# A change to a kernel

A Trainium2 kernel in raw Bass. Each change is traced through the code before it is run; then its result is given, and at the end why.

## The inputs

From the reference program:

~~~python
D_MODEL = 1024
BATCH = 1
SEQ = 512
DEPTH = 2
CHUNK = 64
Q_BLOCK = 128
D_MIX = D_MODEL
SSD_WIDTH = D_MIX // 2
SSD_HEAD_DIM = 64
SSD_HEADS = SSD_WIDTH // SSD_HEAD_DIM
SSD_GROUPS = 2
SSD_HPG = SSD_HEADS // SSD_GROUPS
SSD_STATE = 128
SSD_CONV = 4
SSD_CONV_DIM = SSD_WIDTH + 2 * SSD_GROUPS * SSD_STATE
SSD_IN = SSD_WIDTH + SSD_CONV_DIM + SSD_HEADS
FOX_WIDTH = D_MIX // 4
FOX_HEAD_DIM = 64
FOX_HEADS = FOX_WIDTH // FOX_HEAD_DIM
FOX_IN = 3 * FOX_WIDTH + FOX_HEADS
SCONV_WIDTH = D_MIX - SSD_WIDTH - FOX_WIDTH
SCONV_K = 3
SCONV_IN = 3 * SCONV_WIDTH
D_IN_PROJ = SSD_IN + FOX_IN + SCONV_IN
D_FF = 2816
ALPHA = (2 * DEPTH) ** 0.25
BETA = (8 * DEPTH) ** -0.25
LN_EPS = 1e-5
RMS_EPS = 1e-5
N_SUB = 3
_first_inputs = first_inputs
_narrow_inputs = first_inputs
GRID_W = 64
CTX_LEN = 256
N_MIXERS = 2
GQA_HEADS = 16
GQA_KV_HEADS = 4
GQA_GROUP = GQA_HEADS // GQA_KV_HEADS
GQA_HEAD_DIM = D_MODEL // GQA_HEADS
MLA_HEADS = 16
MLA_Q_RANK = (3 * D_MODEL) // 8
def setup_inputs(seed=0):
    out = dict(first_inputs(seed))
    for name, value in second_inputs(seed + 1).items():
        if name != "x":
            out[name + "_2"] = value
    return out
def setup_inputs(seed=0):
    import zlib
    import numpy as np
    out = dict(_drawn_inputs(seed))
    spreads = {}
    factors = {'fox_f_bias': 4.432,
     'ctx_2': 4.912,
     'gqa_q_norm_2': 8.0,
     'gqa_k_norm_2': 8.0,
     'mla_q_norm_2': 8.0,
     'mla_kv_norm_2': 8.0}
    for name, (base, spread) in spreads.items():
        noise = np.random.default_rng([zlib.crc32(name.encode()), seed]).standard_normal(out[name].shape)
        drawn = base * np.exp(spread * noise) if base else spread * noise
        out[name] = __import__('jax').numpy.asarray(drawn.astype(out[name].dtype))
    for name, factor in factors.items():
        out[name] = (out[name] * factor).astype(out[name].dtype)
    return out
~~~

## The kernel

This version passes the check below. Parts that the changes do not touch are left out, as marked.

~~~python
from contextlib import ExitStack
import concourse.bass as bass
from concourse import mybir
F32 = mybir.dt.float32
F32R = mybir.dt.float32r
ALU = mybir.AluOpType
ACT = mybir.ActivationFunctionType
AX_X = mybir.AxisListType.X
P = 128
D = 1024
DC = D // P
SEQ = 512
CTX = 256
KEYS = SEQ + CTX
HALF = 256
NT_OF = {"lat": SEQ, "ctx": CTX}
GROUPS = ((0, 1), (1, 2), (2, 4), (4, 6), (6, 8))
# ... lines 18 to 24 stand in the diff
RAW = 4
UNROLL = 4
ALPHA = float((2 * DEPTH) ** 0.25)
LN_EPS, RMS_EPS, NORM_EPS = 1e-5, 1e-5, 1e-6
SSD_H, SSD_P = 8, 64
FOX_H, HD = 4, 64
XBC, FQ, FK, Z, CG, XIN, BG = 0, 8, 10, 12, 16, 18, 20
# ... lines 32 to 34 left out
HEADS = 16
# ... lines 36 to 41 left out
EARLY = (1, 5, 7)
# ... lines 43 to 45 left out
    def __init__(self, name, n, tpu, kc, evac, out=P, streams=("lat",), src="h", row=0, dst=None):
        self.name, self.n, self.tpu, self.kc, self.evac, self.out = name, n, tpu, kc, evac, out
        self.streams, self.src, self.row, self.dst = streams, src, row, dst
        self.ada = []
        self.width = tpu * kc * out
        self.tiles = row if row else tpu
        self.events = 1 if evac == "gateup" else self.tiles
        self.nbuf = 4 if row or (self.tiles >= 2 and len(streams) == 1) else 2
        self.norm = None
        self.extra = 0
        self.gate = {}
# ... lines 57 to 59 left out
        self.lo, self.hi, self.m, self.u0, self.a0, self.p0 = lo, hi, m, u0, a0, p0
class Part:
    def __init__(self, st, c0, idx, nidx):
        self.st, self.c0, self.idx, self.nidx = st, c0, idx, nidx
        self.cs = slice(c0, c0 + HALF)
class Norm:
    def __init__(self, name, eps, m, streams=("lat",)):
# ... lines 67 to 72 stand in the diff
    def lin(*a, **k):
        s.append(("lin", Linear(*a, **k)))
    def norm(*a):
        s.append(("norm", Norm(*a)))
    def ffn(l, which):
        for g, nc in enumerate(FF_GROUPS):
# ... lines 79 to 85 stand in the diff
        lin(f"mix_x_{l}", NX // 2, 2, DC, "copy", dst="proj")
        lin(f"mix_dt_{l}", 1, 1, DC, "copy", out=SSD_H + FOX_H)
# ... lines 88 to 123 left out
def number(sched):
    units = tiles = events = 0
    ada = len(EARLY)
    parts = len(EARLY) * ada_parts(0)
    m, u0 = 0, len(DIRECT) + len(EARLY)
    unit_tiles = []
    last_bank = 0
    events = 4
    side = {"lat": 0, "ctx": 0}
    n_parts = n_normed = 0
    for j, item in enumerate(sched):
        if item[0] == "lin":
# ... lines 136 to 142 stand in the diff
        if item[0] in ("norm", "ctx_in"):
            nm = item[1]
            nm.prev = sched[j - 1][1] if j and item[0] == "norm" else None
            nm.next = sched[j + 1][1] if sched[j + 1:] else None
# ... lines 147 to 155 left out
    for item in sched:
        if item[0] in ("norm", "ctx_in"):
# ... lines 158 to 194 left out
        yield a, b, next((seg for seg in ln.ada if seg.lo + shift <= a < seg.hi + shift), None)
# ... lines 196 to 224 left out
def build(nc, t_in, out):
    sched = schedule()
    unit_tiles = number(sched)
    cols, n_params = param_table()
    with ExitStack() as ctx:
# ... lines 230 to 242 left out
        def sem(name):
            return ctx.enter_context(nc.semaphore(name))
# ... lines 245 to 252 left out
        ones = place("ones", [P, P], F32, after("ident"))
# ... lines 254 to 292 left out
        x_sum, m0, ssum, rstd = {}, {}, {}, {}
        free = after("hid_lo")
        for st in ("lat", "ctx"):
# ... lines 296 to 301 left out
        for before, item in zip(sched, sched[1:]):
# ... lines 303 to 327 left out
        csum = place("csum", [P, 4, SSD_H], F32, after("cbm"))
# ... lines 329 to 412 left out
        ps = ctx.enter_context(nc.psum_tensor("ps", [P, 8, SEQ], F32))
        B_SUM, B_SQ, B_ADA = (4, 6, 4), 5, 7
        B_FIRST = {"lat": 6, "ctx": 5}
        X = {"lat": x_lat, "ctx": x_ctx}
        H = {"lat": (h_hi, h_lo), "ctx": (hc_hi, hc_lo)}
        HID = {"lat": (hid2_hi, hid2_lo), "ctx": (hidc_hi, hidc_lo)}
        MODT = {"lat": mod_lat, "ctx": mod_ctx}
        AFF = {"lat": aff_lat, "ctx": aff_ctx}
        NT = NT_OF
# ... lines 422 to 437 left out
        def dest(ln, st, i):
            c0, n = COL0[st], NT[st]
            return {"proj": lambda: proj[:, at(i), :], "q": lambda: q_t[:, at(i), c0:c0 + n],
                    "k": lambda: k_t[:, at(i), c0:c0 + n]}[ln.dst]()
        def row_dest(ln, unit, t):
# ... lines 443 to 454 stand in the diff
        s_x = sem("ctx_loaded")
# ... lines 456 to 478 left out
        s_wlo = sem("weights_split")
# ... lines 480 to 483 left out
        s_tile = sem("tile_ready")
        s_part = sem("ada_partial_products")
        s_ada = sem("ada_unit_used")
        s_asum = sem("ada_unit_summed")
        s_keep = sem("ada_sums_kept")
        s_evac = sem("tile_evacuated")
        s_gate = sem("gate_activated")
# ... lines 491 to 495 left out
        s_cent = sem("ln_shifted")
# ... lines 497 to 503 stand in the diff
        s_sd = sem("ln_deviation")
# ... lines 505 to 510 left out
        s_hhi = sem("h_rounded")
# ... lines 512 to 518 stand in the diff
        m_ahd = sem("a_head_exp")
# ... lines 520 to 679 left out
        class Walk:
# ... lines 681 to 687 left out
            def norm_done(self, norm):
                assert norm.name != "in"
                ns = len(norm.streams)
                self.parts += len(norm.parts)
                if norm.name:
# ... lines 693 to 700 stand in the diff
        def affine(norm, st):
            b, p = MODT[st], norm.side[st]
            return b[:, p, DC:2 * DC], b[:, p, 0:DC], AFF[st][:, 0:DC], AFF[st][:, DC:2 * DC]
        NV = 5
        def in_vectors(p):
# ... lines 706 to 713 stand in the diff
            nxt = next((i for i in sched[j + 1:] if i[0] != "ctx_in"), None)
            return nxt[1] if nxt and nxt[0] == "lin" else None
# ... lines 716 to 721 left out
        def _(eng):
# ... lines 723 to 738 left out
            for j, item in enumerate(sched):
# ... lines 740 to 747 left out
                elif item[0] == "lin":
# ... lines 749 to 754 left out
                    for i in range(peel if ln.g0 else 0):
# ... lines 756 to 759 left out
                        eng.wait_ge(s_wlo, ln.g0 + i - 1)
# ... lines 761 to 905 left out
                    eng.tensor_scalar(sq_h["lat"][:, k, :], x_lat[:, k, :], g[:, k:k + 1], b[:, k:k + 1], ALU.mult, ALU.add)\
# ... lines 907 to 1042 left out
        def _(eng):
# ... lines 1044 to 1092 left out
                eng.activation(gate_t[:, pos % 2, 0:SEQ], ps[:, tile_bank(ln, 2 * pos, "lat"), :], ACT.Silu)\
# ... lines 1094 to 1134 left out
            def both_streams(ln, following):
                relu = ln.evac == "relu2"
                for i in range(2, ln.n + 2):
# ... lines 1138 to 1141 left out
                    if i < ln.n:
                        eng.wait_ge(s_tile, (i - 1) * ln.tiles + ln.t0)
# ... lines 1144 to 1150 left out
            def linear(ln, following):
                if len(ln.streams) > 1 and ln.n > 1:
                    return both_streams(ln, following)
                lag = min(2, ln.n)
                if ln.halved is not None:
                    third_unit(ln)
                for lo, hi, _ in runs(ln, 2, lag + (ln.halved is not None), ln.n):
                    for it, u, i in steps(eng, lo, hi):
                        eng.wait_ge(s_tile, (i - 2) * ln.tiles + (ln.t0 + ln.tiles))
                        round_weights(ln, i, it, lo + u)
                        evacuate(ln, i - 2, it, lo + u - 2)
                finish(ln, lag, following)
                if ln.evac in ("gateup", "relu2"):
                    w.hid += ln.n * ln.events
# ... lines 1165 to 1175 left out
            def first_mean(norm):
                for i, st in enumerate(norm.streams):
                    eng.wait_ge(s_m0, w.st + i + 1)
                    eng.activation(m0[st][:, :], ps[:, B_FIRST[st], 0:NT[st]], ACT.Copy, scale=1.0 / (4 * P))\
                       .then_inc(s_m0c, 1)
            def squares(norm, j):
# ... lines 1182 to 1199 stand in the diff
                eng.wait_ge(s_rstd, 4 * part.nidx + 3)
                eng.activation(r, r, ACT.Sqrt, bias=eps_t[:, e:e + 1]).then_inc(s_sd, 1)
            def modulated(norm, part, k0, k1):
                x, hi = X[part.st], H[part.st][0]
                g, b, _, _ = affine(norm, part.st)
                for k in range(k0, k1):
                    if norm.name:
                        eng.wait_ge(s_v, len(GROUPS) * part.nidx + GROUP_OF[k] + 1)
                    eng.activation(hi[:, k, part.cs], x[:, k, part.cs], ACT.Identity, bias=b[:, k:k + 1],
                                   scale=g[:, k:k + 1]).then_inc(s_nhi, 1)
            def final(norm, part, k0, k1):
                x = X[part.st]
                for k in range(k0, k1):
                    eng.wait_ge(s_v, len(GROUPS) * part.nidx + GROUP_OF[k] + 1)
# ... lines 1214 to 1233 left out
            def start(norm):
                g, b, _, _ = affine(norm, "lat")
# ... lines 1236 to 1246 left out
                eng.activation(rstd["lat"][:, :], ps[:, 5, :], ACT.Sqrt, bias=eps_t[:, 0:1]).then_inc(i_root, 1)
# ... lines 1248 to 1252 left out
            def linear_then_norm(ln):
                norm = ln.norm
# ... lines 1255 to 1271 stand in the diff
                eng.wait_ge(s_vec, w.vec + 3)
                modulated(norm, norm.parts[0], 0, DC)
                w.norm_done(norm)
            def mixer(mx):
                M, l, lp = w.mixer, mx.l, mx.p
                c0 = 24 * M
# ... lines 1278 to 1286 left out
                def silu(pr):
                    eng.wait_ge(m_conv, c0 + 6 * (pr + 1))
# ... lines 1289 to 1613 left out
        def _(eng):
            w = Walk()
            eng.wait_ge(s_const, N_CONST)
            def ada_sums(m, i, a, b):
# ... lines 1618 to 1623 left out
                mm.then_inc(s_asum, 1)
# ... lines 1625 to 1628 left out
            def first_mean(norm):
                for i, st in enumerate(norm.streams):
                    eng.wait_ge(s_xsum, w.xsum + 2 * len(norm.streams) + i + 1)
                    eng.matmul(ps[:, B_FIRST[st], 0:NT[st]], ones[:, :], x_sum[st][:, :], start=True, stop=True,
                               skip_group_check=True).then_inc(s_m0, 1)
# ... lines 1634 to 1640 stand in the diff
                if j:
# ... lines 1642 to 1657 stand in the diff
                def chunk_ready(n_st, k):
# ... lines 1659 to 1661 left out
                    elif ln.src == "hid":
                        eng.wait_ge(s_hid, w.hid - ln.kc + k + 1)
                    elif ln.name.startswith("mix_out"):
                        eng.wait_ge(s_hlo, w.h_chunks - DC + k + 1)
                def part_mm(u, q, part, k, bank):
                    hi, lo = chunk(ln, part.st, k)
                    slot, ws = (ln.g0 + u) % 2, slice((q * ln.kc + k) * P, (q * ln.kc + k + 1) * P)
                    return passes(ps[:, bank, part.cs], w_hi[:, slot, ws], w_lo[:, slot, ws], hi[:, part.cs],
                                  lo[:, part.cs], k == 0, k == ln.kc - 1)
                def after_norm(norm, before_it, closing):
# ... lines 1672 to 1686 stand in the diff
                            if k in [g[0] for g in GROUPS]:
                                eng.wait_ge(s_nlo, len(GROUPS) * p.idx + GROUP_OF[k] + 1)
                            pair(0, p, k)
# ... lines 1690 to 1703 stand in the diff
                        for k in range(DC) if wide > 1 else ():
                            pair(1, p, k, (1,))
                    return wide
                def third_tile(q):
                    if q == 0:
                        eng.wait_ge(s_wlo1, ln.halved + 1)
                    else:
                        eng.wait_ge(s_wlo, ln.g0 + 3)
                    if ln.evac == "copy" or ln.evac == "gateup" and q:
                        eng.wait_ge(s_evac, ln.e0 + (q + 1 if ln.evac == "copy" else 1))
                    else:
                        eng.wait_ge(s_gate, w.hid + q + 1)
                def main(u, i, first=False, third=False):
                    if third:
                        third_tile(0)
                    else:
                        eng.wait_ge(s_wlo, i + (ln.g0 + 1))
# ... lines 1721 to 1743 left out
                    else:
                        for q in range(ln.tpu):
# ... lines 1746 to 1751 left out
                            elif ln.evac != "gateup" and not (first and q < ln.nbuf):
                                eng.wait_ge(s_evac, i * ln.tpu + (ln.e0 + q - ln.nbuf + 1))
                            for st in ln.streams:
                                for k in range(ln.kc):
                                    hi, lo = chunk(ln, st, k)
                                    ws = slice((q * ln.kc + k) * P, (q * ln.kc + k + 1) * P)
                                    if first and q == 0:
                                        chunk_ready(ln.streams.index(st), k)
                                    mm = passes(ps[:, tile_bank(ln, tile, st), 0:NT[st]], w_hi[:, slot, ws],
# ... lines 1761 to 1767 stand in the diff
                        eng.wait_ge(s_evac, ln.e0 + m - ln.nbuf + 1)
                        for st in ln.streams:
                            for k in range(ln.kc):
# ... lines 1771 to 1797 stand in the diff
                        ada_sums(seg.m, i + (seg.u0 - seg.lo), i + a, (a + pos) % 2)
# ... lines 1799 to 1801 left out
                done = 1
                if ln.g0 == 0:
                    done = 2
                elif norm:
                    done = after_norm(norm, before_it, list(range(1, len(norm.parts))))
# ... lines 1807 to 1810 left out
                if before and before.ada:
                    ada_of(before, before.n - 2)
                    if ln.n > 1:
                        main(1, 1)
                        done = 2
# ... lines 1816 to 1818 left out
                else:
                    if ln.halved is not None:
                        main(2, 2, third=True)
                        ada_of(ln, 0)
                        done = 3
                    for lo, hi, seg in runs(ln, 2, done, ln.n):
                        for it, u, i in steps(eng, lo, hi):
                            main(lo + u, i)
                            if ln.g0 == 0 and lo + u == 7:
                                eng.wait_ge(s_late, 1)
                            ada(seg, lo + u - 2, i - 2)
                if ln.evac in ("gateup", "relu2"):
                    w.hid += ln.n * ln.events
            def start(ln):
# ... lines 1833 to 1842 left out
                def chunks(u, ks):
                    eng.wait_ge(s_wlo, u + 1)
# ... lines 1845 to 1853 left out
                for k in range(DC):
                    if k % 2 == 0:
                        eng.wait_ge(i_x[k // 2], 16)
                    mm = eng.matmul(ps[:, 4, :], inv_d[:, :], x_lat[:, k, :], start=k == 0, stop=k == DC - 1,
                                    skip_group_check=True)
# ... lines 1859 to 2057 left out
                def tile(ln, u, q):
                    j = ln.t0 - lq.t0 + 2 * u + q
                    slot = (ln.g0 + u) % 2
                    eng.wait_ge(s_wlo, ln.g0 + u + 1)
                    eng.wait_ge(s_evac, lq.e0 + j - 1)
                    for st in ln.streams:
                        hi, lo = operand(ln, st)
                        for k in range(DC):
                            ws = slice((q * DC + k) * P, (q * DC + k + 1) * P)
                            mm = passes(ps[:, tile_bank(ln, j, st), 0:NT[st]], w_hi[:, slot, ws], w_lo[:, slot, ws],
                                        hi[:, k, 0:NT[st]], lo[:, k, 0:NT[st]], k == 0, k == DC - 1)
                    mm.then_inc(s_tile, 1)
# ... lines 2070 to 2128 left out
                def tile(ln, u, q, banks):
                    for st, bank in zip(ln.streams, banks):
                        hi, lo = operand(ln, st)
                        for k in range(ln.kc):
                            mm = passes(ps[:, bank, 0:NT[st]], *weights(ln, u, q, k), hi[:, k, 0:NT[st]],
                                        lo[:, k, 0:NT[st]], k == 0, k == ln.kc - 1)
                    mm.then_inc(s_tile, 1)
# ... lines 2136 to 2315 left out
            for j, item in enumerate(sched):
# ... lines 2317 to 2321 left out
                elif item[0] == "lin":
                    ln = item[1]
                    norm = sched[j - 1][1] if sched[j - 1][0] == "norm" else None
                    before_it = side if norm and len(ln.streams) > len(norm.streams) else []
# ... lines 2326 to 2330 left out
                        mixer(MIX[w.mixer])
                    elif ln is lkv:
                        linear(ln, None, norm, before_it, first_only=True)
                        mla_projections()
                    elif ln not in CUSTOM:
                        linear(ln, sched[j - 1][1] if sched[j - 1][0] == "lin" else None, norm, before_it)
                    if norm:
                        w.norm_done(norm)
                    w.events = ln.e0 + ln.n * ln.events + ln.extra
                elif item[0] == "gqa":
# ... lines 2341 to 2344 left out
        def _(eng):
# ... lines 2346 to 2350 left out
            def split_weights(ln, i, it, pos):
                slot = (ln.g0 + pos) % 2
                eng.wait_ge(s_whi, i + (ln.g0 + 1))
                eng.tensor_tensor(w_lo[:, slot, 0:ln.width], raw[:, slot, 0:ln.width],
                                  w_hi[:, slot, 0:ln.width].bitcast(F32), ALU.subtract).then_inc(s_wlo, 1)
            def split_half(ln, h):
# ... lines 2357 to 2361 left out
                eng.tensor_tensor(w_lo[:, slot, c], raw[:, slot, c], w_hi[:, slot, c].bitcast(F32), ALU.subtract)\
                   .then_inc(s_wlo if h else s_wlo1, 1)
            def second_unit_half(ln, h):
# ... lines 2365 to 2369 left out
                eng.tensor_tensor(w_lo[:, slot, c], raw[:, slot, c], w_hi[:, slot, c].bitcast(F32), ALU.subtract)\
                   .then_inc(s_wlo if h else s_wlo2, 1)
# ... lines 2372 to 2393 left out
                eng.tensor_tensor(val_t[:, pos % 2, 0:SEQ], ps[:, tile_bank(ln, 2 * pos + 1, "lat"), :],
                                  gate_t[:, pos % 2, 0:SEQ], ALU.mult).then_inc(s_evac, 1)
# ... lines 2396 to 2477 left out
            def squared(ln, i, q):
                eng.wait_ge(s_gate, i * 2 + (w.hid + q + 1))
# ... lines 2480 to 2483 left out
            def split_hidden(ln, i, q):
                eng.wait_ge(s_hidhi, i * 2 + (w.hid + q + 1))
# ... lines 2486 to 2506 left out
            def x_ready(parts_behind=0):
                if w.parts:
                    eng.wait_ge(s_xa, DC * (w.parts - parts_behind))
                else:
                    eng.wait_ge(i_xa, DC)
            def first_gate():
                gate = mod_lat[:, sched[0][1].side["lat"], 2 * DC:3 * DC]
                eng.wait_ge(s_asum, len(EARLY) + 5)
                eng.tensor_tensor(gate, ps[:, B_ADA, 2 * DC:3 * DC], pc("ada_b_0", 2 * DC, DC), ALU.add).then_inc(s_late, 1)
                eng.wait_ge(s_late, 1)
                eng.tensor_scalar(gate, gate, 0.5, None, ALU.mult).then_inc(s_late, 1)
                eng.wait_ge(s_late, 2)
            def linear(ln, following, parts_behind=0):
                lag = min(2, ln.n)
                eng.wait_ge(s_evac, ln.e0)
                if ln.evac == "resid":
                    x_ready(parts_behind)
                if len(ln.streams) > 1 and ln.n > 1:
                    both_streams(ln, following)
                else:
                    if ln.halved is not None:
                        third_unit(ln)
                        ada_of(ln, 0)
                    for lo, hi, seg in runs(ln, 2, lag + (ln.halved is not None), ln.n):
                        for it, u, i in steps(eng, lo, hi):
                            split_weights(ln, i, it, lo + u)
                            evacuate(ln, i - 2, it, lo + u - 2)
                            if ln.g0 == 0 and lo + u == 8:
                                first_gate()
                            ada(seg, i - 2, it, lo + u - 2)
                    finish(ln, lag, following)
                w.events = ln.e0 + ln.n * ln.events + ln.extra
                if ln.evac in ("gateup", "relu2"):
                    w.hid += ln.n * ln.events
            def vectors_of(norm):
# ... lines 2542 to 2544 left out
                eng.wait_ge(s_asum, norm.asum)
                if m in KEPT.values():
                    eng.wait_ge(s_keep, sorted(KEPT.values()).index(m) + 1)
# ... lines 2548 to 2551 left out
                for st in norm.streams:
                    v = int(st == "ctx") if nv == 2 else 0
                    mod = MODT[st][:, norm.side[st], :]
                    shift, scale, gate = (mod[:, i * DC:(i + 1) * DC] for i in range(3))
# ... lines 2556 to 2572 left out
            def shifted(norm, pairs):
                for i, st in enumerate(norm.streams):
                    eng.wait_ge(s_m0c, w.st + i + 1)
                    for j in pairs:
# ... lines 2577 to 2605 stand in the diff
                total, squares, r = ps[:, B_SUM[j], 0:HALF], ps[:, B_SQ, 0:HALF], rstd[part.st][:, part.cs]
                mean = m0[part.st][:, part.cs]
                eng.wait_ge(s_cent, w.cent + 4 * len(norm.streams))
                eng.wait_ge(s_total, part.nidx + 1)
                eng.tensor_scalar(mean, total, 1.0 / D, None, ALU.mult).then_inc(s_rstd, 1)
                eng.wait_ge(s_rstd, 4 * part.nidx + 1)
                eng.tensor_tensor(r, mean, mean, ALU.mult).then_inc(s_rstd, 1)
                eng.wait_ge(s_rstd, 4 * part.nidx + 2)
                eng.wait_ge(s_total2, part.nidx + 1)
                eng.scalar_tensor_tensor(r, squares, 1.0 / D, r, ALU.mult, ALU.subtract).then_inc(s_rstd, 1)
            def inverse(norm, j):
                part = norm.parts[j]
                r = rstd[part.st][:, part.cs]
                eng.wait_ge(s_sd, part.nidx + 1)
                eng.reciprocal(r, r).then_inc(s_rstd, 1)
            def centred(norm, j, g):
                part, (k0, k1) = norm.parts[j], GROUPS[g]
# ... lines 2623 to 2631 stand in the diff
                part, (k0, k1) = norm.parts[j], GROUPS[g]
                x, n = X[part.st][:, k0:k1, part.cs], k1 - k0
                if j or g > 1:
                    centred(norm, j, g)
                eng.wait_ge(s_rstd, 4 * part.nidx + 4)
                eng.wait_ge(s_u, len(GROUPS) * part.nidx + g + 1)
                eng.tensor_tensor(x, x, rstd[part.st][:, part.cs].unsqueeze(1).broadcast_to([P, n, HALF]), ALU.mult)\
                   .then_inc(s_v, 1)
            def split_part(norm, part, g):
# ... lines 2641 to 2643 left out
                eng.tensor_tensor(lo[:, k0:k1, part.cs], h32[:, k0:k1, part.cs],
# ... lines 2645 to 2653 stand in the diff
                inverse(norm, 0)
                for j, part in enumerate(parts):
                    for g in range(len(GROUPS)):
                        scaled(norm, j, g)
# ... lines 2658 to 2664 stand in the diff
                        split_part(norm, part, 4)
                    halves = j == 0 and norm.next and norm.next.halved is not None
# ... lines 2667 to 2674 left out
            def linear_then_norm(ln):
                norm = ln.norm
                eng.wait_ge(s_evac, ln.e0)
# ... lines 2678 to 2685 stand in the diff
                                                     MODT[st][:, ln.gate[st], 2 * DC + m:2 * DC + m + 1], x, ALU.mult,
                                                     ALU.add)
# ... lines 2688 to 2712 stand in the diff
                g, b, xg, xb = affine(norm, "lat")
# ... lines 2714 to 2716 left out
                def modulation(p):
# ... lines 2718 to 2720 left out
                    if p != 1:
                        eng.wait_ge(i_dir, max(IN_ORDER.index(u) + 1 for u in units if u in DIRECT))
                    if p in (1, 3):
                        eng.wait_ge(s_asum, EARLY.index(4 + p) + 1)
# ... lines 2725 to 2738 left out
                        eng.tensor_scalar(sq_h["lat"][:, DC - 1, :], x_lat[:, DC - 1, :], g[:, DC - 1:DC], b[:, DC - 1:DC],
                                          ALU.mult, ALU.add).then_inc(i_n7, 1)
# ... lines 2741 to 2743 left out
                    eng.tensor_tensor(h_lo[:, c, :], sq_h["lat"][:, c, :], h_hi[:, c, :].bitcast(F32), ALU.subtract)\
# ... lines 2745 to 2847 left out
                def tile(j):
                    src = ps[:, j % 2, :]
                    eng.wait_ge(s_tile, lp.t0 + j + 1)
                    if j < 2:
                        a = eng.tensor_scalar(proj[:, FQ + j, :], src, HD ** -0.5, None, ALU.mult)
                    elif j < XIN - NX:
                        a = eng.tensor_copy(proj[:, NX + j, :], src)
                    elif j < BG - NX:
                        c = proj[:, CG + j - (XIN - NX), :]
                        eng.wait_ge(s_evac, lp.e0 + CG - NX + j - (XIN - NX) + 1)
                        a = eng.tensor_tensor(c, src, c, ALU.mult)
                    else:
                        eng.wait_ge(m_sc, NSC * M + 3 * (j - (BG - NX) + 1))
                        a = eng.tensor_tensor(proj[:, NX + j, :], src, proj[:, XIN + j - (BG - NX), :], ALU.mult)
                    a.then_inc(s_evac, 1)
# ... lines 2863 to 3282 left out
def kernel(**inputs):
# ... lines 3284 to 3288 left out
    def tiles(w, kc, per):
        n = w.shape[1] // P
        return np.ascontiguousarray(w.reshape(kc, P, n // per, per, P).transpose(2, 1, 3, 0, 4)
                                    .reshape(n // per, P, per * kc * P))
# ... lines 3293 to 3299 left out
    for l in range(DEPTH):
# ... lines 3301 to 3304 left out
        for which in (1, 2):
            w_in, w_out = a[f"ffn{which}_w_in"][l], a[f"ffn{which}_w_out"][l]
            c0 = 0
            for g, nc_ in enumerate(FF_GROUPS):
                part = slice(c0 * P, (c0 + nc_) * P)
# ... lines 3310 to 3316 stand in the diff
        t[f"mix_x_{l}"] = tiles(xbc, DC, 2)
        t[f"mix_p_{l}"] = tiles(np.concatenate([q, k, z, cg, xin, bg], axis=1), DC, 2)
# ... lines 3319 to 3360 left out
        c0, width = cols[name]
# ... lines 3362 to 3393 left out
~~~

## The check

Each version is built for the chip and then run in the instruction-level simulator with its race detector on. The run must end, and the outputs must be finite and agree with the reference within bounds. A version can fail by a data race, a semaphore race, a deadlock, NaN or inf, wrong values, a read of memory that it has not written, or a refusal by the build. The simulator fills memory that was never written with NaN and refuses most reads of bytes that still belong to an earlier tile. The race detector takes semaphore waits and drains, with what follows from them, as order. Queue order serves between TensorE's matmuls and transposes, except in the row-tile case below; on another engine it does not order a compute instruction's write after an earlier compute instruction's read, whatever the distance. It also counts as data races, when nothing orders them, two engines on one PSUM bank and 32-partition quadrant, reads included; two matmuls from different row tiles of one tiling mode into one bank and quadrant; and two Pool instructions in which different Q7 cores both read or both write the same 16 partitions, the cores being counted from each operand's start partition. A wait on an engine's compute instruction covers its earlier compute instructions. Most reads of SBUF or PSUM bytes last written under another tensor's name are refused, padding included.

## Change 1, to the kernel above

~~~diff
--- before.py
+++ after.py
@@ -18,7 +18,7 @@
 GROUP_OF = (0, 1, 2, 2, 3, 3, 4, 4)
 DEPTH = 2
 FF = 2816
-FF_GROUPS = (12, 10)
+FF_GROUPS = (7, 7, 8)
 FF2 = 4096
 G2 = 8
 SLOT = 2048
@@ -67,6 +67,8 @@
         self.name, self.eps, self.m, self.streams = name, eps, m, streams
         self.prev = self.next = None
         self.parts, self.side = [], {}
+def out_tiles(g):
+    return 2 if g + 1 == len(FF_GROUPS) else 1
 def schedule():
     both = ("lat", "ctx")
     s = [("start", Norm("in", LN_EPS, 0))]
@@ -79,7 +81,8 @@
             lin(f"ffn{which}_in_{l}_{g}", nc, 2, DC, "gateup")
             if (l, which, g) == (1, 2, 1):
                 s.append(("ctx_in", Norm(None, None, 6, ("ctx",))))
-            lin(f"ffn{which}_out_{l}_{g}", DC, 1, nc, "resid", src="hid")
+            per = out_tiles(g)
+            lin(f"ffn{which}_out_{l}_{g}", DC // per, per, nc, "resid", src="hid")
     for l in range(DEPTH):
         ffn(l, 1)
         norm(f"b1_{l}_0", LN_EPS, 3 * l + 1)
@@ -136,7 +139,7 @@
             item[1].gate = dict(side)
             if sched[j + 1:] and sched[j + 1][0] == "norm":
                 item[1].norm = sched[j + 1][1]
-                item[1].extra = sum(NT_OF[st] // HALF for st in item[1].streams) - 1
+                item[1].extra = 2 * sum(NT_OF[st] // HALF for st in item[1].streams) - 2
         if item[0] == "start":
             side["lat"] ^= 1
             item[1].side, item[1].next = dict(side), sched[j + 1][1]
@@ -443,12 +446,6 @@
             return {"vrow": lambda: vrow[:, t, :], "gv": lambda: gv[:, t, :]}[ln.dst]()
         def squares_of(norm, st):
             return (sq_h if norm.prev and norm.prev.src == "hid" else sq_a)[st]
-        def last_bank(ln, part):
-            if part.st == "ctx":
-                return 3
-            if len(ln.streams) == 1 and ln.norm.next and len(ln.norm.next.streams) > 1:
-                return 0 if part.c0 else 1
-            return 2 if part.c0 else tile_bank(ln, DC - 1, "lat") if len(ln.streams) > 1 else 3
         def tile_bank(ln, tile, st):
             return tile % ln.nbuf + (2 if st == "ctx" else 0)
         s_par = sem("params_loaded")
@@ -497,7 +494,7 @@
         s_csum = sem("ln_shifted_summed")
         s_sq = sem("ln_squared")
         s_ss = sem("ln_squares_summed")
-        s_sq7 = sem("ln_last_squared")
+        s_sq7 = sem("ln_last_tiles_squared")
         s_total = sem("ln_totals")
         s_total2 = sem("ln_totals_of_squares")
         s_rstd = sem("ln_rstd_steps")
@@ -512,7 +509,7 @@
         s_hlo = sem("h_split")
         s_xa = sem("x_ready_for_resid")
         s_fin = sem("final_affine")
-        s_last = sem("last_tile_ready")
+        s_last = sem("last_tiles_ready")
         m_dt = sem("dt_rows_turned")
         m_sp = sem("softplus_steps")
         m_spe = sem("softplus_exp")
@@ -693,8 +690,8 @@
                     self.st += ns
                     self.cent += 4 * ns
                     self.xsum += 3 * ns
-                    self.csum += 2 * ns
-                    self.sq += 4 * ns
+                    self.csum += ns
+                    self.sq += 3 * ns
                     self.ss += 5 * ns
                 if norm.m is not None:
                     self.vec += ns * (7 if norm.name else 3)
@@ -706,8 +703,8 @@
             return NV * (p + 1)
         def tile_evac(norm, tile):
             return norm.prev.e0 + tile + 1
-        def last_evac(norm, j):
-            return norm.prev.e0 + DC + j
+        def part_evac(norm, j, q):
+            return norm.prev.e0 + DC - 1 + 2 * j + q
         def preceded(j):
             return sched[j - 1][0] in ("lin", "norm", "ctx_in", "start")
         def following_of(j):
@@ -1182,18 +1179,14 @@
                 ns = len(norm.streams)
                 for i, st in enumerate(norm.streams):
                     k = slice(2 * j, 2 * j + 2)
-                    eng.wait_ge(s_cent, w.cent + (2 * i + j + 1 if j < 2 else 2 * ns + 2 * i + 1))
+                    eng.wait_ge(s_cent, w.cent + (3 * i + j + 1 if j < 2 else 3 * ns + i + 1))
                     eng.activation(squares_of(norm, st)[:, k, :], X[st][:, k, :], ACT.Square).then_inc(s_sq, 1)
-            def square_before_last(norm):
-                ns = len(norm.streams)
-                for i, st in enumerate(norm.streams):
-                    eng.wait_ge(s_evac, tile_evac(norm, DC - 2))
-                    eng.activation(squares_of(norm, st)[:, DC - 2, :], X[st][:, DC - 2, :], ACT.Square).then_inc(s_sq, 1)
             def square_last(norm, j):
                 part = norm.parts[j]
-                eng.wait_ge(s_evac, last_evac(norm, j))
-                eng.activation(squares_of(norm, part.st)[:, DC - 1, part.cs], X[part.st][:, DC - 1, part.cs], ACT.Square)\
-                   .then_inc(s_sq7, 1)
+                for q in range(2):
+                    eng.wait_ge(s_evac, part_evac(norm, j, q))
+                    eng.activation(squares_of(norm, part.st)[:, DC - 2 + q, part.cs], X[part.st][:, DC - 2 + q, part.cs],
+                                   ACT.Square).then_inc(s_sq7, 1)
             def deviation(norm, j):
                 part = norm.parts[j]
                 r, e = rstd[part.st][:, part.cs], 0 if norm.eps == LN_EPS else 2
@@ -1255,17 +1248,13 @@
                 for i in range(2, ln.n):
                     eng.wait_ge(s_tile, ln.t0 + (i - 1) * ln.tiles)
                     round_weights(ln, i, 0, i)
-                    if i == ln.n - 1 and ln.tpu == 2 or i == ln.n - 2 and ln.tpu == 1:
+                    if i == ln.n - 1:
                         first_mean(norm)
                         squares(norm, 0)
                         squares(norm, 1)
-                if ln.tpu == 1:
-                    squares(norm, 2)
                 if norm.next:
                     ahead(norm.next, 0, 1)
-                if ln.tpu == 2:
-                    squares(norm, 2)
-                square_before_last(norm)
+                squares(norm, 2)
                 apply(norm)
                 w.norm_done(norm)
             def context_in(norm):
@@ -1634,7 +1623,7 @@
             def totals_begun(norm, j):
                 part, ns = norm.parts[j], len(norm.streams)
                 c = part.cs
-                eng.wait_ge(s_csum, w.csum + 2 * ns)
+                eng.wait_ge(s_csum, w.csum + ns)
                 eng.matmul(ps[:, B_SUM[j], 0:HALF], ones[:, :], x_sum[part.st][:, c], start=True, stop=False,
                            skip_group_check=True)
                 eng.wait_ge(s_ss, w.ss + 5 * ns)
@@ -1642,16 +1631,22 @@
                     eng.wait_ge(s_rstd, 4 * part.nidx - 1)
                 eng.matmul(ps[:, B_SQ, 0:HALF], ones[:, :], ssum[part.st][:, c], start=True, stop=False,
                            skip_group_check=True)
-                eng.wait_ge(s_sq, w.sq + 4 * ns)
+            def close_sum(norm, j):
+                part = norm.parts[j]
+                c = part.cs
+                eng.wait_ge(s_evac, part_evac(norm, j, 0))
+                eng.matmul(ps[:, B_SUM[j], 0:HALF], ones[:, :], X[part.st][:, DC - 2, c], start=False, stop=False,
+                           skip_group_check=True)
+                eng.wait_ge(s_evac, part_evac(norm, j, 1))
+                eng.matmul(ps[:, B_SUM[j], 0:HALF], ones[:, :], X[part.st][:, DC - 1, c], start=False, stop=True,
+                           skip_group_check=True).then_inc(s_total, 1)
+            def close_squares(norm, j):
+                part = norm.parts[j]
+                c = part.cs
+                eng.wait_ge(s_sq7, 2 * part.nidx + 1)
                 eng.matmul(ps[:, B_SQ, 0:HALF], ones[:, :], squares_of(norm, part.st)[:, DC - 2, c], start=False,
                            stop=False, skip_group_check=True)
-            def close(norm, j):
-                part = norm.parts[j]
-                c = part.cs
-                eng.wait_ge(s_evac, last_evac(norm, j))
-                eng.matmul(ps[:, B_SUM[j], 0:HALF], ones[:, :], X[part.st][:, DC - 1, c], start=False, stop=True,
-                           skip_group_check=True).then_inc(s_total, 1)
-                eng.wait_ge(s_sq7, part.nidx + 1)
+                eng.wait_ge(s_sq7, 2 * part.nidx + 2)
                 eng.matmul(ps[:, B_SQ, 0:HALF], ones[:, :], squares_of(norm, part.st)[:, DC - 1, c], start=False,
                            stop=True, skip_group_check=True).then_inc(s_total2, 1)
             def linear(ln, before, norm, before_it, first_only=False):
@@ -1672,15 +1667,15 @@
                     wide = 1 if len(ln.streams) > 1 or ln.n == 1 else 2
                     parts = before_it + norm.parts
                     eng.wait_ge(s_wlo, ln.g0 + 1)
-                    eng.wait_ge(s_evac, tile_evac(norm, DC - 2))
+                    eng.wait_ge(s_evac, part_evac(norm, 0, 1) if before_it else tile_evac(norm, DC - 3))
                     def pair(u, p, k, qs=(0, 1)):
                         for q in qs:
                             mm = part_mm(u, q, p, k, tile_bank(ln, u * ln.tpu + q, p.st))
                             if p is parts[-1] and k == DC - 1:
                                 mm.then_inc(s_tile, 1)
                     for n, p in enumerate(parts):
-                        if p in norm.parts and len(ln.streams) > 1:
-                            eng.wait_ge(s_evac, last_evac(norm, len(norm.parts) - 1 if before_it else norm.parts.index(p)))
+                        if p in norm.parts and len(norm.streams) > 1:
+                            eng.wait_ge(s_evac, part_evac(norm, norm.parts.index(p), 1))
                         if p in norm.parts and closing[:1] == [2]:
                             totals_begun(norm, 2)
                         for k in range(DC):
@@ -1690,14 +1685,16 @@
                             if wide > 1 and n + 1 == len(parts) and k == DC - 2:
                                 continue
                             if p in norm.parts and k == 3 and closing:
-                                close(norm, closing.pop(0))
+                                close_sum(norm, closing[0])
+                            if p in norm.parts and k == 4 and closing:
+                                close_squares(norm, closing.pop(0))
                             if wide > 1 and n + 1 == len(parts):
                                 if k == DC - 1:
                                     pair(1, p, k - 1, (0,))
                                 pair(1, p, k, (0,))
                         if wide > 1 and n + 1 < len(parts):
                             eng.wait_ge(s_wlo2, ln.halved)
-                            eng.wait_ge(s_evac, last_evac(norm, 1))
+                            eng.wait_ge(s_evac, part_evac(norm, 1, 1))
                             for k in range(DC):
                                 pair(1, p, k, (0,))
                             eng.wait_ge(s_wlo, ln.g0 + 2)
@@ -1761,7 +1758,7 @@
                                                 w_lo[:, slot, ws], hi, lo, k == 0, k == ln.kc - 1)
                             mm.then_inc(s_tile, 1)
                 def then_norm(norm, done):
-                    for m in range(ln.tpu * done, DC - 1):
+                    for m in range(ln.tpu * done, DC - 2):
                         u, q = divmod(m, ln.tpu)
                         if q == 0:
                             eng.wait_ge(s_wlo, ln.g0 + u + 1)
@@ -1771,27 +1768,30 @@
                                 hi, lo = chunk(ln, st, k)
                                 ws = slice((q * ln.kc + k) * P, (q * ln.kc + k + 1) * P)
                                 slot = (ln.g0 + u) % 2
+                                if m == 4 and k == 6 and st == "lat":
+                                    first_mean(norm)
                                 mm = passes(ps[:, tile_bank(ln, m, st), 0:NT[st]], w_hi[:, slot, ws], w_lo[:, slot, ws],
                                             hi, lo, k == 0, k == ln.kc - 1)
                         mm.then_inc(s_tile, 1)
-                        if m == 4:
-                            first_mean(norm)
-                    u, q = divmod(DC - 1, ln.tpu)
-                    if q == 0:
-                        eng.wait_ge(s_wlo, ln.g0 + u + 1)
-                    eng.wait_ge(s_evac, ln.e0 + DC - ln.nbuf)
+                    eng.wait_ge(s_wlo, ln.g0 + ln.n)
                     for j, part in enumerate(norm.parts):
-                        if part.c0:
-                            eng.wait_ge(s_evac, tile_evac(norm, DC - 2))
-                        for k in range(ln.kc):
-                            if j == 1 and k == 2:
-                                close(norm, j - 1)
-                            mm = part_mm(u, q, part, k, last_bank(ln, part))
-                        mm.then_inc(s_tile if j + 1 == len(norm.parts) else s_last, 1)
-                        if j < 2:
-                            totals_begun(norm, j)
+                        for q in range(2):
+                            m = DC - 2 + q
+                            if j == 0:
+                                eng.wait_ge(s_evac, ln.e0 + m - ln.nbuf + 1)
+                            for k in range(ln.kc):
+                                if j == 1 and q == 0 and k == 2:
+                                    totals_begun(norm, 0)
+                                    close_sum(norm, 0)
+                                if j == 1 and q == 0 and k == 4:
+                                    close_squares(norm, 0)
+                                mm = part_mm(ln.n - 1, q, part, k, tile_bank(ln, m, part.st))
+                            mm.then_inc(s_tile if j + 1 == len(norm.parts) else s_last, 1)
+                        if j == 1:
+                            totals_begun(norm, 1)
                     if not norm.next:
-                        close(norm, len(norm.parts) - 1)
+                        close_sum(norm, 1)
+                        close_squares(norm, 1)
                 def ada(seg, pos, i):
                     if seg:
                         a = seg.a0 - seg.lo
@@ -2577,29 +2577,22 @@
                         x = X[st][:, 2 * j:2 * j + 2, :]
                         eng.tensor_tensor(x, x, m0[st][:, :].unsqueeze(1).broadcast_to([P, 2, NT[st]]), ALU.subtract)\
                            .then_inc(s_cent, 1)
-            def shifted_sums(norm, k):
+            def shifted_sums(norm):
                 ns = len(norm.streams)
                 for i, st in enumerate(norm.streams):
-                    a = X[st][:, 4, :]
-                    if k == 5:
-                        eng.wait_ge(s_cent, w.cent + 2 * ns + 2 * i + 1)
-                    else:
-                        a = x_sum[st][:, :]
-                        eng.wait_ge(s_csum, w.csum + i + 1)
-                        eng.wait_ge(s_cent, w.cent + 4 * ns)
-                        eng.wait_ge(s_evac, tile_evac(norm, 6))
-                    eng.tensor_tensor(x_sum[st][:, :], a, X[st][:, k, :], ALU.add).then_inc(s_csum, 1)
-            def last_tile(ln, j):
-                part = ln.norm.parts[j]
-                x = X[part.st][:, DC - 1, part.cs]
-                if j == 0:
+                    eng.wait_ge(s_cent, w.cent + 3 * ns + i + 1)
+                    eng.tensor_tensor(x_sum[st][:, :], X[st][:, 4, :], X[st][:, 5, :], ALU.add).then_inc(s_csum, 1)
+            def last_tile(ln, j, q):
+                part, m = ln.norm.parts[j], DC - 2 + q
+                x = X[part.st][:, m, part.cs]
+                if j == 0 and q == 0:
                     eng.wait_ge(s_cent, w.cent + 4 * len(ln.norm.streams))
                 if j + 1 < len(ln.norm.parts):
-                    eng.wait_ge(s_last, w.last + j + 1)
+                    eng.wait_ge(s_last, w.last + 2 * j + q + 1)
                 else:
-                    eng.wait_ge(s_tile, ln.t0 + DC)
-                eng.scalar_tensor_tensor(x, ps[:, last_bank(ln, part), part.cs],
-                                         MODT[part.st][:, ln.gate[part.st], 3 * DC - 1:3 * DC], x, ALU.mult, ALU.add)\
+                    eng.wait_ge(s_tile, ln.t0 + m + 1)
+                eng.scalar_tensor_tensor(x, ps[:, tile_bank(ln, m, part.st), part.cs],
+                                         MODT[part.st][:, ln.gate[part.st], 2 * DC + m:2 * DC + m + 1], x, ALU.mult, ALU.add)\
                    .then_inc(s_evac, 1)
             def deviation(norm, j):
                 part = norm.parts[j]
@@ -2623,9 +2616,9 @@
                 x, n = X[part.st][:, k0:k1, part.cs], k1 - k0
                 eng.wait_ge(s_rstd, 4 * part.nidx + 1)
                 if j == 0 and g == 0:
-                    eng.wait_ge(s_evac, tile_evac(norm, 6))
+                    eng.wait_ge(s_evac, tile_evac(norm, DC - 3))
                 if k1 == DC:
-                    eng.wait_ge(s_evac, last_evac(norm, j))
+                    eng.wait_ge(s_evac, part_evac(norm, j, 1))
                 eng.tensor_tensor(x, x, m0[part.st][:, part.cs].unsqueeze(1).broadcast_to([P, n, HALF]), ALU.subtract)\
                    .then_inc(s_u, 1)
             def scaled(norm, j, g):
@@ -2645,9 +2638,10 @@
                                   hi[:, k0:k1, part.cs].bitcast(F32), ALU.subtract).then_inc(s_nlo, 1)
             def apply(ln, norm):
                 parts = norm.parts
-                last_tile(ln, 0)
+                last_tile(ln, 0, 0)
                 if norm.next:
                     ahead(norm.next, 0, 1)
+                last_tile(ln, 0, 1)
                 deviation(norm, 0)
                 centred(norm, 0, 0)
                 centred(norm, 0, 1)
@@ -2658,7 +2652,8 @@
                         if norm.next and g:
                             split_part(norm, part, g - 1)
                         if g == 3 and j + 1 < len(parts):
-                            last_tile(ln, j + 1)
+                            last_tile(ln, j + 1, 0)
+                            last_tile(ln, j + 1, 1)
                     if j + 1 < len(parts):
                         deviation(norm, j + 1)
                     if norm.next:
@@ -2678,8 +2673,6 @@
                 x_ready()
                 def tile(m):
                     eng.wait_ge(s_tile, ln.t0 + m + 1)
-                    if m == 6:
-                        eng.wait_ge(s_cent, w.cent + 4 * len(norm.streams))
                     for st in ln.streams:
                         x = X[st][:, m, :]
                         a = eng.scalar_tensor_tensor(x, ps[:, tile_bank(ln, m, st), 0:NT[st]],
@@ -2688,25 +2681,20 @@
                     a.then_inc(s_evac, 1)
                     if m == 2 and norm.next:
                         vectors_of(norm)
-                    elif m == 4:
-                        eng.wait_ge(s_evac, tile_evac(norm, 3))
-                        shifted(norm, (0, 1))
                     elif m == 5:
                         eng.wait_ge(s_evac, tile_evac(norm, 5))
-                        shifted(norm, (2, 3))
-                        shifted_sums(norm, 5)
-                    elif m == 6:
-                        shifted_sums(norm, 6)
+                        shifted(norm, (2,))
+                        shifted_sums(norm)
                 for i in range(2, ln.n):
                     for m in range((i - 2) * ln.tpu, (i - 1) * ln.tpu):
                         tile(m)
                     split_weights(ln, i, 0, i)
+                eng.wait_ge(s_evac, tile_evac(norm, 3))
+                shifted(norm, (0, 1, 3))
                 for m in range((ln.n - 2) * ln.tpu, (ln.n - 1) * ln.tpu):
                     tile(m)
-                for m in range((ln.n - 1) * ln.tpu, DC - 1):
-                    tile(m)
                 apply(ln, norm)
-                w.last += len(norm.parts) - 1
+                w.last += 2 * (len(norm.parts) - 1)
                 w.norm_done(norm)
                 w.events = ln.e0 + ln.n * ln.events + ln.extra
             def start(norm):
@@ -3310,7 +3298,7 @@
                 gate, up = w_in[:, :FF][:, part], w_in[:, FF:][:, part]
                 both = np.stack([gate.reshape(D, nc_, P), up.reshape(D, nc_, P)], axis=2).reshape(D, 2 * nc_ * P)
                 t[f"ffn{which}_in_{l}_{g}"] = tiles(both, DC, 2)
-                t[f"ffn{which}_out_{l}_{g}"] = tiles(w_out[part], nc_, 1)
+                t[f"ffn{which}_out_{l}_{g}"] = tiles(w_out[part], nc_, out_tiles(g))
                 c0 += nc_
         w = a["mix_w_in"][l]
         z, xbc, dt, q, k, v, f, bg, cg, xin = np.split(w, np.cumsum([512, 1024, 8, 256, 256, 256, 4, 256, 256]), axis=1)
~~~

### Trace

1. The diff in order.
- `FF_GROUPS` becomes (7, 7, 8). `out_tiles` gives 1, 1, 2. The last `ffn_out` is `Linear(n=4, tpu=2, kc=8)`.
- `extra` becomes 2·parts − 2.
- `last_bank` is deleted, and final tiles use `tile_bank`.
- `s_sq7` and `s_last` now count two tiles per part.
- Walk steps change: `csum` ns, `sq` 3ns. `last_evac` becomes `part_evac`.
- ACT: `squares` thresholds change, `square_before_last` goes, `square_last` covers two tiles, and `squares` calls move.
- PE: `totals_begun` is trimmed, and `close` splits into `close_sum` and `close_squares`. `after_norm` waits change. `then_norm` runs the whole tiles up to tile 5, then tiles 6 and 7 part by part.
- DVE: `shifted_sums`, `last_tile(j, q)`, `centred`, `apply` and the order inside `linear_then_norm` change.
- Host: weight tiling of `ffn_out` uses `out_tiles`.

2. Sizes. A last-group `ffn_out` unit is tpu·kc·out = 2·8·128 = 2048, and `SLOT = 2048`. The other `ffn_out` units are 7·128 = 896, and `gateup` units are 2·8·128 = 2048. The groups sum to 22 = 2816/128. The host call reshapes 1024 columns into 4 units of 2 tiles, matching `DC // per`. This closes.

3. Does the event count agree with `part_evac`? `ln.n * ln.events` = 8, plus 2p − 2, gives 6 + 2p. Tiles 0 to 5 give 6 evacuations, and p parts of two tiles give 2p. `part_evac(0,0)` = e0+7 is the seventh increment. For p = 2, `part_evac(1,1)` = e0+8−1+3 = e0+10 is the last. The two agree.

4. `s_cent`. DVE runs `shifted(norm, (0, 1, 3))` stream by stream, giving 3 per stream, then `(2,)` for each. With ns = 2, the lat pairs 0, 1, 3 are 1, 2, 3, the ctx ones 4, 5, 6, and pair 2 is 7, 8. ACT waits 3i+j+1 for j < 2, which is 1, 2 and 4, 5. For j = 2 it waits 7 and 8. `shifted_sums` waits 3·ns+i+1, the same. `last_tile(0,0)` waits 4·ns, so the shift of tiles 6 and 7 has landed. Squares number 3 per stream, matching `sq += 3*ns`. These close.

5. Could the early mean deadlock? DVE does tiles 0,1, split 2, tiles 2,3, split 3, then `shifted` waits on `s_m0c`. ACT reaches `first_mean` at i = 3, after `s_tile` t0+4 and `round_weights(3)`. PE issues `first_mean` at m = 4, k = 6. It needs `s_wlo` g0+3 (split 2, done) and `s_evac` e0+4−nbuf+1, which is e0+1 or, with nbuf 2, e0+3. DVE supplies both beforehand. The interruption writes banks 6 and 5, while tile 4 uses bank 0 (and 2 for ctx), so no open group is cleared. The producer of `x_sum` is in left-out lines. No cycle shows.

6. `s_last`: PE adds one for each (j, q) with j+1 < p. DVE waits `w.last + 2*j + q + 1`, and `w.last` grows by 2(p−1). `s_tile` gets six plus two from the last part, and DVE waits t0+7 and t0+8. The counts close.

7. PSUM banks of the last two tiles, single stream: nbuf = 4, so `tile_bank` gives 2 for m = 6 and 3 for m = 7, with the part choosing only columns. PE's order:
- j=0, q=0: wait `s_evac` ≥ e0+3, write bank 2 columns 0:256, increment `s_last` (1).
- j=0, q=1: wait e0+4, write bank 3 columns 0:256, increment `s_last` (2).
- j=1, q=0: the guard `if j == 0` skips the wait. k = 0 and k = 1 write bank 2 columns 256:512.
- Only at k == 2 come `totals_begun(norm, 0)` and `close_sum(norm, 0)`, with waits on `part_evac(0,0)` = e0+7 and e0+8.

8. What does DVE do meanwhile? `last_tile(ln, 0, 0)` waits `s_last` ≥ w.last+1 and reads `ps[:, 2, 0:256]`, then increments `s_evac` to e0+7. Is anything ordering that read before PE's j=1, q=0, k=0 matmul? PE's latest `s_evac` wait is e0+4, and its `s_wlo` wait concerns weights split earlier. The j=0, q=1 matmuls follow from the first increment, not from DVE's read. Nothing between them waits for e0+7. Both touch bank 2, all four quadrants. Disjoint columns do not help: the Trainium skill's PSUM page says two engines on the same bank and quadrant collide whichever bytes they touch. The pair is unordered.

9. Does the later wait save it? At k = 2 the wait covers the rest, and j=1, q=1 on bank 3 follows `part_evac(0,1)`. The k = 0 and 1 passes lie before it. The deleted `last_bank` put the two lat halves in separate banks (3 and 2, or 1 and 0), with a wait on `tile_evac(norm, DC - 2)` for the second half.

10. Two streams: nbuf = 2, tiles 6 and 7 use lat banks 0 and 1. j=0 waits e0+5 and e0+6. j=1, q=0 again writes bank 0 with no wait for e0+7, which DVE's read of bank 0 completes. The same hole is present. The ctx part uses banks 2 and 3 after e0+8, and tiles 4 and 5 are evacuated by then.

11. `after_norm` with `before_it`: a single-stream norm followed by a two-stream linear. PE waits only `part_evac(norm, 0, 1)` = e0+8, then writes ctx tiles into banks 2 and 3. DVE's `last_tile(ln, 1, 0)` and `(1, 1)` read banks 2 and 3 and complete at e0+9 and e0+10. The removed banks 0 and 1 case had kept these apart. This is a second unordered pair.

12. `close_sum` at k == 3 in `after_norm`: group 2 is split at g = 3, just before DVE's `last_tile(1, ·)`, so PE reaches it and DVE proceeds. `close_squares` at k == 4 needs `s_sq7`, whose calls in ACT's `apply` are left out. No deadlock is visible.

13. Weighing: the counts, sizes and shift order hold. The bank sharing of steps 7 and 8 is present at the first linear-then-norm on every schedule, since no semaphore carries DVE's read to PE before k = 2. Step 11 adds another. Values would probably stay right because columns differ, so the expected report is an unordered bank access between TensorE and VectorE.

Verdict before the run: it fails with a data race (chance of passing: 5 in 100).

### Result

The version failed with a data race.

~~~text
PsumBankConflict: PSUM bank conflict (core 0): Activation READ(ps) and the earlier PE WRITE(ps) both use PSUM bank 0, partitions 0-31, and nothing orders them: the earlier instruction is PE instruction #465 and engine Activation is only synchronized with PE instructions through #446.
Prior Instruction I-7437 :  PE Matmult out=[dt.float32@ps_set:[[4096, 128], [1, 512]]] in=[dt.float32r@hid_lo_76_set+2560:[[6144, 128], [1, 512]], dt.float32r@w_hi_53_set+2688:[[4096, 128], [1, 128]]] start_tensor_calc=False stop_tensor_calc=False tile_size=(128, 128) tile_position=(0, 0) 
Current Instruction I-2664 : ACT Activation wait:S[tile_ready]>=14 out=[dt.float32@gate_t_81_set:[[1024, 128], [1, 512]]] in=[dt.float32@ps_set:[[4096, 128], [1, 512]], 0, 1, 0] func=ActivationFunctionType.Silu  update:S[gate_activated]++1
~~~

## Trying a fix

The Silu waits for `tile_ready` 14, the last tile of `ffn_in_0_0`, and reads gate tile 12: bank 12 % 4 = 0. PE's matmul (`hid_lo` offset 2560, `w_hi` 2048+640) is chunk 5 of `ffn_out_0_0`'s first tile, also bank 0. `chunk_ready` delays only chunk 6 for the last hidden unit. The 7s in `FF_GROUPS` cause this; with 12 units the last pair used banks 2 and 3. PE must await the last evacuation when `kc` is odd; that keeps the grouping. Seven units also never reach `first_gate` (position 8) or PE's `s_late` wait (7). The bank sharing of steps 7, 8, 10 and 11 is real, and a two-stream `after_norm` enters banks 0 and 1 before part 1 is read. These need waits too.

~~~diff
--- before.py
+++ after.py
@@ -1656,4 +1656,6 @@
                         eng.wait_ge(t_y, a.u0 + a.per_head * (2 * k + 2))
                     elif ln.src == "hid":
+                        if k == 0 and ln.kc % 2:
+                            eng.wait_ge(s_evac, ln.e0)
                         eng.wait_ge(s_hid, w.hid - ln.kc + k + 1)
                     elif ln.name.startswith("mix_out"):
@@ -1668,5 +1670,5 @@
                     parts = before_it + norm.parts
                     eng.wait_ge(s_wlo, ln.g0 + 1)
-                    eng.wait_ge(s_evac, part_evac(norm, 0, 1) if before_it else tile_evac(norm, DC - 3))
+                    eng.wait_ge(s_evac, part_evac(norm, 1, 1) if before_it else tile_evac(norm, DC - 3))
                     def pair(u, p, k, qs=(0, 1)):
                         for q in qs:
@@ -1676,5 +1678,5 @@
                     for n, p in enumerate(parts):
                         if p in norm.parts and len(norm.streams) > 1:
-                            eng.wait_ge(s_evac, part_evac(norm, norm.parts.index(p), 1))
+                            eng.wait_ge(s_evac, part_evac(norm, max(norm.parts.index(o) for o in norm.parts if o.st == p.st), 1))
                         if p in norm.parts and closing[:1] == [2]:
                             totals_begun(norm, 2)
@@ -1780,4 +1782,6 @@
                             if j == 0:
                                 eng.wait_ge(s_evac, ln.e0 + m - ln.nbuf + 1)
+                            elif j == 1:
+                                eng.wait_ge(s_evac, part_evac(norm, 0, q))
                             for k in range(ln.kc):
                                 if j == 1 and q == 0 and k == 2:
@@ -1825,7 +1829,7 @@
                         for it, u, i in steps(eng, lo, hi):
                             main(lo + u, i)
-                            if ln.g0 == 0 and lo + u == 7:
-                                eng.wait_ge(s_late, 1)
                             ada(seg, lo + u - 2, i - 2)
+                    if ln.g0 == 0:
+                        eng.wait_ge(s_late, 1)
                 if ln.evac in ("gateup", "relu2"):
                     w.hid += ln.n * ln.events
@@ -2532,7 +2536,7 @@
                             split_weights(ln, i, it, lo + u)
                             evacuate(ln, i - 2, it, lo + u - 2)
-                            if ln.g0 == 0 and lo + u == 8:
-                                first_gate()
                             ada(seg, i - 2, it, lo + u - 2)
+                    if ln.g0 == 0:
+                        first_gate()
                     finish(ln, lag, following)
                 w.events = ln.e0 + ln.n * ln.events + ln.extra
~~~

The wait for `ln.e0` puts the last Silu and product before bank 0 is rewritten, and chunk 6 already needed that product, so no new cycle arises. `first_gate` still needs five sums, which positions 0 to 4 supply, and PE stops before the sixth. The new part waits rest on reads that VectorE reaches without PE's next tiles. Left-out code for `ctx_in`, the custom linears or the remaining odd-unit counts could hide another fault, so the odds are about even. Chance of passing: 50 in 100.

The patched version deadlocked.

~~~text
DeadlockException: Deadlock detected!
simulate(): machine quiescent with 24 timeline(s) still parked — deadlock:
  core 0 I-17071: parked on SemWait { wait: SyncWait { sync_type: semaphore, id: 135, ant_name: Some("weights_split"), wait_mode: sem_ge_imm, wait_value: Some(185), wait_reg: None }, receive_overhead_ns: 12 }
  core 0 I-1871: parked on SemWait { wait: SyncWait { sync_type: semaphore, id: 163, ant_name: Some("modulation_steps"), wait_mode: sem_ge_imm, wait_value: Some(38), wait_reg: None }, receive_overhead_ns: 35 }
  core 0 I-1872: parked on DeviceAcquire { device: Engine { engine: Pool, component: WAIT_STAGE }, role: OTHER, parts: DeviceParts { mask: 65535, mode: 0 } }
  core 0 I-1873: parked on DeviceAcquire { device: Engine { engine: Pool, component: WAIT_STAGE }, role: OTHER, parts: DeviceParts { mask: 65535, mode: 0 } }
[cut]
~~~

### A second try, on top of the first

The first patch removed the reported bank conflict; the run now stops late in the schedule, on a fault that it hid. The message is cut. Pool waits for `modulation_steps` 38. Five named one-stream norms add 7 each, 35, and the nameless `ctx_in` adds 3, so 38 is very likely its last vector step, in layer 1's second feed-forward. A wait on `weights_split` 185, likely PE's, is parked too. `(l, which, g) == (1, 2, 1)` once meant the last group; with three groups it puts `ctx_in` before a middle `ffn_out`. PE then gets `before` as None, so any `ada` units left from the `ffn_in` are likely never summed, while the vectors wait for `norm.asum`. A repair can return `ctx_in` to just before the closing linear, where its neighbours expect it, so the index follows `len(FF_GROUPS)`.

~~~diff
--- before.py
+++ after.py
@@ -80,5 +80,5 @@
         for g, nc in enumerate(FF_GROUPS):
             lin(f"ffn{which}_in_{l}_{g}", nc, 2, DC, "gateup")
-            if (l, which, g) == (1, 2, 1):
+            if (l, which, g) == (1, 2, len(FF_GROUPS) - 1):
                 s.append(("ctx_in", Norm(None, None, 6, ("ctx",))))
             per = out_tiles(g)
~~~

The context input again stands between the last `ffn_in` and the `ffn_out` that a norm follows, as in the passing version, with 38 units ahead of it in that block instead of 22, so its modulation sums should be complete. Numbering is derived from the schedule and moves with it. The ada diagnosis rests on left-out lines, and nothing after this point has yet run: the two-stream waits and later norms could still show a race or a deadlock. Chance of passing: 60 in 100.

The patched version passed the check.

The patched version passed, but was not run on a chip. It cures the bank conflict and keeps (7, 7, 8). No run tested the `s_late`, `first_gate` or part waits alone. Chunks 0 to 5 lose their overlap with the last evacuation, and the context part now waits for `part_evac(norm, 1, 1)`. The second cause guessed at left-out lines: "PE then gets `before` as None" held in the passing kernel too, where `ctx_in` also preceded `ffn_out`. The second try's "instead of 22" counts the placement it repairs, 7 + 8 + 7; the passing kernel had 30 units ahead of `ctx_in` in that block, 12 + 8 + 10.

## Why change 1 failed

The deciding rule is the check's: two engines on one PSUM bank and quadrant need an order between them, reads included. The Trainium skill's PSUM page gives the same rule. The even groups (12, 10) protected these lines before: they ended in banks 2 and 3, so the next linear could start in bank 0 before the last evacuation.

The deadlock follows another rule: a wait is met only if enough increments are issued and none that it needs stands behind the waiter; the cut message does not tell which of the two failed. The group index 1 named the last group of two and the middle one of three. Moving `ctx_in` alone ended the deadlock. Which sum or step was missing lies in left-out lines.

A chip would be harmed by the first fault: the PSUM page reports error 1004 and wrong reads when such accesses overlap, and k = 0 may overwrite the gate tile before Silu reads it.

The trace in hindsight. The predicted outcome, a data race, was reached by a cause that the message does not name. Steps 7 and 8 decided it with a TensorE/VectorE pair in the norm's last tiles. Step 2 tested the groups' sizes only, not the bank of the last gate tile, and no step looked at the literals 7, 8 and `(1, 2, 1)` that assume the old groups.

Step 13 is false in "between TensorE and VectorE": the printed pair is Activation and PE. Its "Values would probably stay right because columns differ" is unsafe: the PSUM page measured wrong data for colliding reads at disjoint columns too.

The faults of steps 7, 8, 10 and 11 follow from the printed code, but neither message reports them. The patched version orders them with `part_evac(norm, 0, q)` and with waits for the last part of a stream. Steps 5 and 12 rested partly on left-out lines.

To carry over. When a change alters how many units a double-buffered linear has, compute the PSUM banks of all tiles of its last unit and compare them with the next linear's first tile, especially where that first tile skips the evacuation wait and only its last chunk waits for the reader. Then look for every literal position or group index that assumed the old counts.
